# A change to a kernel

A Trainium2 kernel in raw Bass. Each change is traced through the code before it is run; then its result is given, and at the end why.

## The inputs

From the reference program:

~~~python
D_MODEL = 1024
BATCH = 1
SEQ = 512
DEPTH = 2
N_HEADS = D_MODEL // 128
HEAD_DIM = 64
ATTN_W = N_HEADS * 2 * HEAD_DIM
CONV_CH = D_MODEL
CONV_K = 31
D_FF = ((8 * D_MODEL // 3 + 255) // 256) * 256
NUM_BUCKETS = 32
MAX_DISTANCE = 128
Q_BLOCK = 128
N_BRANCH = 2
MIX_IN = 3 * ATTN_W + 2 * CONV_CH + N_BRANCH * D_MODEL
N_MOD = 9
EPS = 1e-6
kernel_name = "hybrid_diffattn_conformer_conv_macaron_adaln"
_drawn_inputs = setup_inputs
def setup_inputs(seed: int = 0) -> dict:
    key = jax.random.key(seed)
    ks = jax.random.split(key, 32)
    def nrm(k, shape, scale):
        return jax.random.normal(k, shape, jnp.float32) * scale
    def gain(k, shape):
        return 1.0 + 0.05 * jax.random.normal(k, shape, jnp.float32)
    L, D = DEPTH, D_MODEL
    return {
        "x": nrm(ks[0], (BATCH, SEQ, D), 1.0),
        "c": nrm(ks[1], (BATCH, D), 1.0),
        "ffn1_norm": gain(ks[2], (L, D)),
        "ffn1_w_in": nrm(ks[3], (L, D, 2 * D_FF), D ** -0.5),
        "ffn1_w_out": nrm(ks[4], (L, D_FF, D), D_FF ** -0.5),
        "mix_norm": gain(ks[5], (L, D)),
        "w_mix_in": nrm(ks[6], (L, D, MIX_IN), D ** -0.5),
        "lambda_q1": nrm(ks[7], (L, HEAD_DIM), 0.1),
        "lambda_k1": nrm(ks[8], (L, HEAD_DIM), 0.1),
        "lambda_q2": nrm(ks[9], (L, HEAD_DIM), 0.1),
        "lambda_k2": nrm(ks[10], (L, HEAD_DIM), 0.1),
        "subln_gain": gain(ks[11], (L, 2 * HEAD_DIM)),
        "w_attn_branch": nrm(ks[12], (L, ATTN_W, D), ATTN_W ** -0.5),
        "conv_dw": nrm(ks[13], (L, CONV_K, CONV_CH), CONV_K ** -0.5),
        "conv_dw_bias": nrm(ks[14], (L, CONV_CH), 0.02),
        "conv_ln_gain": gain(ks[15], (L, CONV_CH)),
        "conv_ln_bias": nrm(ks[16], (L, CONV_CH), 0.02),
        "w_conv_branch": nrm(ks[17], (L, CONV_CH, D), CONV_CH ** -0.5),
        "w_mix_out": nrm(ks[18], (L, D, D), D ** -0.5),
        "ffn2_norm": gain(ks[19], (L, D)),
        "ffn2_w_in": nrm(ks[20], (L, D, 2 * D_FF), D ** -0.5),
        "ffn2_w_out": nrm(ks[21], (L, D_FF, D), D_FF ** -0.5),
        "ada_w": nrm(ks[22], (L, D, N_MOD * D), 0.5 * D ** -0.5),
        "ada_b": nrm(ks[23], (L, N_MOD * D), 0.02),
        "rel_bias": nrm(ks[24], (N_HEADS, NUM_BUCKETS), 0.5),
        "final_norm": gain(ks[25], (D,)),
    }
def setup_inputs(seed=0):
    import zlib
    import numpy as np
    out = dict(_drawn_inputs(seed))
    spreads = {}
    factors = {'ffn1_norm': 5.051,
     'mix_norm': 4.316,
     'lambda_q1': 5.259,
     'lambda_k1': 59.56,
     'lambda_q2': 8.0,
     'lambda_k2': 8.0,
     'subln_gain': 6.356,
     'conv_dw_bias': 8.0,
     'conv_ln_gain': 6.245,
     'conv_ln_bias': 28.801,
     'ffn2_norm': 5.474}
    for name, (base, spread) in spreads.items():
        noise = np.random.default_rng([zlib.crc32(name.encode()), seed]).standard_normal(out[name].shape)
        drawn = base * np.exp(spread * noise) if base else spread * noise
        out[name] = __import__('jax').numpy.asarray(drawn.astype(out[name].dtype))
    for name, factor in factors.items():
        out[name] = (out[name] * factor).astype(out[name].dtype)
    return out
~~~

## The kernel

This version passes the check below. Parts that the changes do not touch are left out, as marked.

~~~python
import math
from contextlib import ExitStack
import numpy as np
import concourse.bass as bass
from concourse import mybir
from concourse.bass import ds
# ... lines 7 to 12 stand in the diff
TOK = 512
DEPTH = 2
HEADS = D // 128
HD = 64
# ... lines 17 to 23 left out
KT = D // P
FT = FF // P
QB = TOK // P
NMOD = 9
CHUNKS_IN = (3, 2)
CHUNKS_OUT = 4
# ... lines 30 to 38 stand in the diff
PH_USES = dict(ffn1_in=FT, ffn1_out=KT // 2, mix=3 * HEADS, gb=KT // 2, ab=KT // 2, brb=KT // 2, mo=KT // 2, ffn2_in=FT, ffn2_out=KT // 2)
def starts(sizes):
    out, at = {}, 0
# ... lines 42 to 45 left out
PAIR0, PAIRS = starts(PH_PAIRS)
USE0, USES = starts(PH_USES)
# ... lines 48 to 53 left out
UNITS = 3 * KT + KT
UNIT_NORM = (0, KT, UNITS - KT)
UNIT_LN = 2 * KT
# ... lines 57 to 63 stand in the diff
PC_DWB, PC_LNG, PC_LNB, PC_SUB, PC_ADA = 24, 32, 40, 48, 49
PC = PC_ADA + NMOD * KT
# ... lines 66 to 81 left out
def build(nc, a, onehot, out):
    ctx = ExitStack()
    names = {}
    def sem(name):
        if name not in names:
            names[name] = ctx.enter_context(nc.semaphore(name))
        return names[name]
    place = [(nc.sbuf_base + 31) // 32 * 32]
    def at(name, shape, dt, offset=None):
        size = int(np.prod(shape[1:])) * 4
        if offset is None:
            offset = place[0]
            place[0] += (size + 31) // 32 * 32
        assert offset + size <= nc.sbuf_usable_end - 64, name
        return nc.alloc_sbuf_tensor_at(name, shape, dt, offset=offset)
    KB = 1024
    X = at("x_res", [P, KT, TOK], F32)
    h0 = place[0]
    HHI = at("h_hi", [P, KT, TOK], F32R)
    HLO = at("h_lo", [P, KT, TOK], F32R)
# ... lines 102 to 104 left out
    whi = [at(f"w_hi{s}", [P, 8, P], F32R) for s in range(2)]
    wlo = [at(f"w_lo{s}", [P, 8, P], F32R) for s in range(2)]
# ... lines 107 to 110 left out
    T = [at(f"scaled{i}", [P, TOK], F32) for i in range(2)]
    JUNK = [at(f"row_junk{i}", [P, D], F32, t0 + i * 4 * KB) for i in range(2)]
    F = [at(f"full{i}", [P, TOK], F32) for i in range(2)]
    raw_at = place[0]
    ada_raw = [at(f"ada_raw{i}", [P, D], F32, None if i < 2 else r0 + 2 * FT * TOK * 4 + (i - 2) * 4 * KB)
# ... lines 116 to 127 stand in the diff
    PT = at("params", [P, DEPTH * PC], F32)
    PT2 = at("params2", [P, 2 * KT], F32)
    CA = at("c_act", [P, KT], F32)
    MODC = at("modulation", [P, DEPTH * NMOD * KT], F32)
# ... lines 132 to 134 left out
    SHP = at("shift_parts", [P, 3, KT, 2], F32R)
# ... lines 136 to 154 left out
    AOHI = at("ao_hi", [P, KT, TOK], F32R, r0)
    AOLO = at("ao_lo", [P, KT, TOK], F32R, r0 + 16 * KB)
    C = at("conv", [P, KT, TOK], F32, r0 + 32 * KB)
    CHI = at("conv_hi", [P, KT, TOK], F32R, r0 + 32 * KB)
    GA = at("gate_a", [P, KT, TOK], F32, r0 + 48 * KB)
    MHI = at("merged_hi", [P, KT, TOK], F32R, r0 + 48 * KB)
    MLO = at("merged_lo", [P, KT, TOK], F32R, r0)
    ph = r0 + 64 * KB
# ... lines 163 to 169 stand in the diff
    CLO = at("conv_lo", [P, KT, TOK], F32R, ph + 16 * KB)
    PR = [[at(f"probs{par}_{m}", [P, (3 + par) * P], F32, ph + 16 * KB + par * 3 * KB + m * (3 + par) * 512)
           for m in range(2)] for par in range(2)]
    z0 = ph + 23 * KB
    Z = at("glu", [P, TOK + 32], F32, z0)
    CAB = [at(f"conv_part{i}", [P, TOK], F32, z0 + 2176 + 2 * KB * i) for i in range(2)]
    ADA0 = at("ada_first", [P, KT, 2 * D], F32, r0)
    XS = at("x_rows", [P, QB, D], F32, r0 + 64 * KB)
# ... lines 178 to 185 left out
    ACC0 = at("ada_acc_first", [P, 2 * D], F32, raw_at)
# ... lines 187 to 189 left out
    bank = [ctx.enter_context(nc.psum_tensor(f"bank{i}", [P, TOK], F32)) for i in range(8)]
    G = bank[0:2]
    S = bank[2:4]
    TP = bank[4:6]
    O = bank[6]
    AUX = bank[7]
# ... lines 196 to 203 left out
    BD = nc.dram_tensor("bias_rows", [HEADS + 1, P * (TOK + P)], F32, kind="Internal")
# ... lines 205 to 215 left out
    w_used = [sem(f"w_used{s}") for s in range(2)]
    acc_read = [sem(f"acc_read{b}") for b in range(2)]
    @block.sync
    def _(sp):
        def slab(pair, slot, src, n=8):
# ... lines 221 to 256 left out
        for half in range(2):
            for t in range(QB):
                sp.wait_ge(sem("y_ready"), (half + 1) * KT // 2)
                c0 = half * (D // 2)
                sp.dma_start(out[0, t * P:(t + 1) * P, c0:c0 + D // 2], YO[:, t, c0:c0 + D // 2]).then_inc(sem("y_out"), 16)
        sp.wait_ge(sem("y_out"), 16 * 2 * QB)
        for s in range(2):
            sp.wait_ge(w_raw[s], 16 * (DEPTH * PAIRS + 1))
    @block.gpsimd
    def _(pool):
        pool.memset(ident[:, :], 0.0).then_inc(sem("ident0"), 1)
# ... lines 268 to 276 stand in the diff
        for k in range(KT):
            pool.dma_start(ADA0[:, k, D:2 * D], w_ada[:, k, D:2 * D]).then_inc(sem(f"ada0_scale{k}"), 16)
        for s in range(2):
            pool.wait_ge(w_raw[s], 16)
        for k in range(KT):
            pool.dma_start(ADA0[:, k, 0:D], w_ada[:, k, 0:D]).then_inc(sem(f"ada0_shift{k}"), 16)
        for l in range(DEPTH):
            for n, name in enumerate(("lambda_q1", "lambda_k1", "lambda_q2", "lambda_k2")):
                pool.dma_start(LV[:, l, n, :], bass.AP(a[name].tensor, l * HD, [[0, P], [1, HD]]))\
                    .then_inc(sem("lambda_in"), 16)
# ... lines 287 to 293 stand in the diff
                    .then_inc(sem(f"ada_in{k % 4}"), 16)
        pool.wait_ge(sem("ada0_step"), 2 * KT)
# ... lines 296 to 301 stand in the diff
            with pool.Fori(0, CHUNKS_OUT) as g:
                ada_chunk(l, g + (2 + CHUNKS_IN[0]), l * NMOD + CHUNK_SEQ["ffn1_out"] + g)
            pool.wait_ge(sem("minus_half"), 1)
            with pool.Fori(0, HEADS) as h:
# ... lines 306 to 315 left out
    def _(act):
        def w_hi_part(pair, slot, n=8):
            act.wait_ge(w_raw[slot], (pair + 1) * 16)
            act.wait_ge(w_used[slot], pair)
            act.activation(whi[slot][:, 0:n, :], raw[slot][:, 0:n, :], ACT.Copy).then_inc(w_hi[slot], 1)
        def root(aux, unit, scale=1.0):
# ... lines 322 to 327 left out
            act.wait_ge(sem("unit_lo"), u if first else u - 1)
# ... lines 329 to 353 left out
        for l in range(DEPTH):
# ... lines 355 to 361 stand in the diff
        for j in range(KT):
            act.wait_ge(sem("xp_ready"), j + 1)
            act.activation(X[:, j, :], bank[2 + j % 2][:, :], ACT.Copy).then_inc(sem("x_ready"), 1)
# ... lines 365 to 386 left out
        def load_bias_tile(h):
            src = BD[ds(h, 1), :]
            src = bass.AP(src.tensor, src.offset + (P - 1), [[TOK + P - 1, P], [1, TOK]])
            act.dma_start(BT[:, :], src).then_inc(sem("bt_in"), 16)
        for l in range(DEPTH):
            for w in range(2):
                n_in, n_out = f"ffn{w + 1}_in", f"ffn{w + 1}_out"
# ... lines 394 to 399 left out
                act.activation(T[0][:, :], F[1][:, :], ACT.Tanh, scale=0.5).then_inc(sem("g_tanh"), 1)
# ... lines 401 to 417 stand in the diff
                    act.wait_ge(sem("lam_dots"), 2 * DEPTH)
                    act.wait_ge(sem("br_again"), 16)
                    act.activation(lam_exp[:, :], lam_dot[:, :], ACT.Exp).then_inc(sem("lam_exps"), 1)
                with act.Fori(0, KT // 2) as i:
# ... lines 422 to 517 left out
                for j in range(KT):
# ... lines 519 to 522 left out
                    if j < KT // 2:
                        act.activation(GB[:, 2 * j, :], G[0][:, :], ACT.Tanh, scale=0.5).then_inc(acc_read[0], 1)
                    if j == 0:
                        weights(0, l * HEADS + HEADS - 1)
                        head_squares(l * HEADS + HEADS - 1)
# ... lines 528 to 536 stand in the diff
                        head_scale(l * HEADS + HEADS - 1)
                    if j == LN_MEAN:
                        act.wait_ge(sem("aux_ready"), l * AUXN + AUX_MEAN + 1)
                        act.activation(F[1][:, :], AUX[:, :], ACT.Copy).then_inc(sem("aux_read"), 1)
# ... lines 541 to 558 left out
    def _(dve):
        def w_lo_part(pair, slot, n=8):
            dve.wait_ge(w_hi[slot], pair + 1)
            dve.tensor_tensor(wlo[slot][:, 0:n, :], raw[slot][:, 0:n, :], whi[slot][:, 0:n, :].bitcast(F32),
                              ALU.subtract).then_inc(w_lo[slot], 1)
# ... lines 564 to 575 left out
            dve.wait_ge(sem("unit_lo"), u if first else u - 1)
            dve.scalar_tensor_tensor(out=T[b][:, :], in0=src, scalar=gain, in1=RSTD[:, :],
                                     op0=ALU.mult, op1=ALU.mult).then_inc(sem("unit_t"), 1)
        def unit_lo(u, b, lo, hi, shift=None):
# ... lines 580 to 585 left out
            ins.then_inc(sem("unit_lo"), 1)
        def unit_rest(u, b, lo, hi):
            dve.wait_ge(sem("unit_hi"), u + 1)
            dve.tensor_tensor(lo, F[b][:, :], hi.bitcast(F32), ALU.subtract).then_inc(sem("unit_lo"), 1)
# ... lines 590 to 640 left out
        def ada_step(seq, k):
            n = seq * KT + k
            dve.wait_ge(sem(f"ada_in{k % 4}"), (seq * (KT // 4) + (k // 4 + 1)) * 16)
            if k == 0:
                dve.wait_ge(sem("acc_parts"), seq)
                ins = dve.tensor_scalar(ACC[:, :], ada_raw[0][:, :], CA[:, 0:1], None, ALU.mult)
            else:
                dve.wait_ge(sem("ada_step"), n)
                ins = dve.scalar_tensor_tensor(out=ACC[:, :], in0=ada_raw[k % 4][:, :], scalar=CA[:, k:k + 1],
                                               in1=ACC[:, :], op0=ALU.mult, op1=ALU.add)
# ... lines 651 to 667 stand in the diff
        def gate_columns(l, k):
            return dve.tensor_scalar(GC[:, k, :], MODC[:, ds(l * (NMOD * KT) + (3 * k + 2) * KT, KT)],
                                     0.5 if k == 1 else 0.25, None, ALU.mult)
        dve.memset(TB[BUCKETS:BUCKETS + 1, :], FAR).then_inc(sem("tb_rows"), 1)
        clear_sum()
# ... lines 673 to 680 stand in the diff
        dve.tensor_copy(TBX[0:BUCKETS + 1, :, :], TB[0:BUCKETS + 1, :].unsqueeze(2).to_broadcast([BUCKETS + 1, HEADS, P // HEADS]))\
            .then_inc(sem("tbx_ready"), 1)
        def first_step(part, name, k):
            acc, cut = ACC0[:, part * D:(part + 1) * D], slice(part * D, (part + 1) * D)
            dve.wait_ge(sem(f"ada0_{name}{k}"), 16)
            if k == 0:
                dve.tensor_scalar(acc, ADA0[:, 0, cut], CA[:, 0:1], None, ALU.mult).then_inc(sem("ada0_step"), 1)
                return
            dve.wait_ge(sem("ada0_step"), (1 - part) * KT + k)
            dve.scalar_tensor_tensor(out=acc, in0=ADA0[:, k, cut], scalar=CA[:, k:k + 1], in1=acc,
                                     op0=ALU.mult, op1=ALU.add).then_inc(sem("ada0_step"), 1)
# ... lines 692 to 706 stand in the diff
        for j in range(KT):
# ... lines 708 to 715 stand in the diff
            for w in range(2):
                n_in, n_out = f"ffn{w + 1}_in", f"ffn{w + 1}_out"
                norm_units(l, 2 * w, l * PAIRS + PAIR0[n_in], (1.0, 1.0))
# ... lines 719 to 728 left out
                dve.wait_ge(sem("g_tanh"), f * FT + 1)
                dve.scalar_tensor_tensor(out=T[1][:, :], in0=T[0][:, :], scalar=1.0, in1=F[1][:, :],
                                         op0=ALU.add, op1=ALU.mult).then_inc(sem("first_t"), 1)
                w_lo_part(l * PAIRS + PAIR0[n_in] + 2, 0)
                dve.wait_ge(sem("first_t"), f + 1)
                dve.scalar_tensor_tensor(out=F[0][:, :], in0=SQ[:, :], scalar=wshift[:, 1:2], in1=T[1][:, :],
# ... lines 735 to 748 stand in the diff
                    w_lo_part(p + 1, 1)
# ... lines 750 to 775 stand in the diff
                    dve.wait_ge(sem("lam_exps"), 1)
# ... lines 777 to 785 left out
                    dve.wait_ge(sem("modc_ready"), (l + 1) * NMOD + 1)
# ... lines 787 to 790 left out
                    dve.wait_ge(sem("modc_ready"), l * NMOD + CHUNKS_IN[0] + 1)
# ... lines 792 to 796 left out
                with dve.Fori(0, KT // 2) as i:
                    for m in range(6):
# ... lines 799 to 806 stand in the diff
                            t = m // 3
                            update_x(p, m % 2, l * USES + USE0[n_out] + i, t, 2 * w, i * 2 + t)
# ... lines 809 to 813 left out
                        if w == 0:
                            for k in OUT_STEPS[m][1:]:
                                ada_step(seq, k)
# ... lines 817 to 823 stand in the diff
                dve.wait_ge(sem("modc_ready"), l * NMOD + CHUNKS_IN[0] + CHUNKS_OUT + 1)
# ... lines 825 to 861 left out
                def mix(h, first):
# ... lines 863 to 865 left out
                    def conv(lo, hi):
                        if not first:
                            taps(h - 1, lo, hi)
# ... lines 869 to 884 left out
                    def combine(i):
# ... lines 886 to 890 left out
                        dve.scalar_tensor_tensor(out=p0, in0=p1, scalar=rlam[:, par:par + 1], in1=p0,
                                                 op0=ALU.mult, op1=ALU.add).then_inc(sem("w_ready"), 1)
# ... lines 893 to 909 stand in the diff
                    combine(3)
                    conv(26, 28)
# ... lines 912 to 936 left out
                def centre(n):
                    dve.tensor_tensor(C[:, n, :], C[:, n, :], F[1][:, :], ALU.subtract).then_inc(sem("xc_ready"), 1)
                def add_ln(n):
                    dve.wait_ge(sem("lnsq"), l * KT + n + 1)
                    dve.wait_ge(sem("lnadd"), l * KT + n)
                    dve.tensor_tensor(SSUM[:, :], SSUM[:, :], (SQ, F[0])[n % 2][:, :], ALU.add).then_inc(sem("lnadd"), 1)
# ... lines 943 to 953 stand in the diff
                            taps(HEADS - 1, *LAST_TAPS[j, t])
                        if (j, t) == (LN_MEAN, 1):
                            chains(HEADS - 1)
                        if (j, t) == (LN_MEAN, 1):
# ... lines 958 to 962 left out
                        if (j, t) == (LN_MEAN + 1, 0):
                            add_ln(0)
                            centre(2)
                            add_ln(1)
# ... lines 967 to 982 stand in the diff
                            unit_scale(ul + n, n % 2, n == 0, C[:, n, :])
                        for n in units:
                            unit_rest(ul + n, n % 2, CLO[:, n, :], CHI[:, n, :])
# ... lines 986 to 992 stand in the diff
                                                 op0=ALU.add, op1=ALU.mult).then_inc(acc_read[t], 1)
# ... lines 994 to 999 stand in the diff
                clear_sum()
                with dve.Fori(0, KT // 2) as i:
                    for t in range(2):
                        p = l * PAIRS + PAIR0["mo"] + i
# ... lines 1004 to 1010 left out
            dve.wait_ge(sem("unit_lo"), DEPTH * UNITS)
# ... lines 1012 to 1016 left out
    def _(pe):
        def slab(pair, slot, acc, hi, lo, k0=0, n=8, first=True, last=True, ready=None, at=()):
            pe.wait_ge(w_hi[slot], pair + 1)
            pe.wait_ge(w_lo[slot], pair + 1)
            for k in range(n):
# ... lines 1022 to 1025 left out
                wh, wl = whi[slot][:, k, :], wlo[slot][:, k, :]
                pe.matmul(acc, wh, hi[:, k0 + k, :], start=first and k == 0, stop=False)
# ... lines 1028 to 1034 stand in the diff
                    at[k]()
                for slot, n in ((1, k - lag), (0, k)):
                    if not 0 <= n < KT:
                        continue
# ... lines 1039 to 1048 stand in the diff
                        pe.matmul(S[slot][:, 0:2], wh, SHP[:, shift, n, :], start=n == 0, stop=False)
                        pe.matmul(S[slot][:, 0:2], wl, SHP[:, shift, n, :], start=False, stop=n == KT - 1)
                    mm = pe.matmul(acc, wl, HHI[:, n, :], start=False, stop=n == KT - 1)
                    if n == KT - 1:
                        if not late:
                            mm.then_inc(w_used[slot], 1)
# ... lines 1055 to 1062 stand in the diff
                        wh, wl = whi[slot][:, n, :], wlo[slot][:, n, :]
                        pe.matmul(S[slot][:, 0:2], wh, SHP[:, shift, n, :], start=n == 0, stop=False)
                        mm = pe.matmul(S[slot][:, 0:2], wl, SHP[:, shift, n, :], start=False, stop=n == KT - 1)
                    mm.then_inc(w_used[slot], 1)
        def entry(l, k, name):
            n = l * 3 + k
            pair, use = l * PAIRS + PAIR0[name], l * USES + USE0[name]
            if n:
# ... lines 1071 to 1077 stand in the diff
        def norm_mean(aux, n8):
# ... lines 1079 to 1104 stand in the diff
        pe.transpose(TP[0][0:BUCKETS, 0:HEADS], TBR[0:HEADS, :], ident[0:HEADS, 0:HEADS]).then_inc(sem("tbp_ready"), 1)
        pe.wait_ge(sem("tbx_ready"), 1)
        wide = TBX[0:BUCKETS + 1, :, :].rearrange("b h c -> b (h c)")
        pe.matmul(TP[1][:, :], wide, OH[0:BUCKETS + 1, 0:TOK], start=True, stop=True)
        pe.matmul(TP[0][:, 0:P], wide, OH[0:BUCKETS + 1, TOK:TOK + P], start=True, stop=True).then_inc(sem("br_ready"), 1)
        for j in range(KT):
            if j >= 2:
                pe.wait_ge(sem("x_ready"), j - 1)
            for t in range(QB):
                if j == 0:
                    pe.wait_ge(sem(f"x_in{t}"), 16)
                mm = pe.transpose(bank[2 + j % 2][:, t * P:(t + 1) * P], XS[:, t, j * P:(j + 1) * P], ident[:, :])
# ... lines 1117 to 1119 left out
        for l in range(DEPTH):
            pe.transpose(TP[l][:, 0:PC], PV[l][0:PC, :], ident[0:PC, 0:PC]).then_inc(sem("ptp_ready"), 1)
        pe.wait_ge(sem("taps_in"), 16 * DEPTH)
        for l in range(DEPTH):
# ... lines 1124 to 1153 stand in the diff
                        seq = l * NMOD + CHUNK_SEQ[n_in] + g
                        for r in range(GROUP):
# ... lines 1156 to 1163 stand in the diff
                    seq = l * NMOD + CHUNK_SEQ[n_out] + i if w == 0 else None
                    for m in range(6):
                        t, g = m // 3, m % 3
                        if g == 0:
                            pe.wait_ge(acc_read[t], l * USES + USE0[n_out] + i)
                        k0 = sum(OUTG[:g])
                        pe.wait_ge(sem("s_lo"), (l * 2 + w) * FT + (k0 + OUTG[g]))
# ... lines 1171 to 1178 stand in the diff
                    si = hh * 4 + (QB - 1 - i)
                    pe.wait_ge(sem("w_ready"), si + 1)
# ... lines 1181 to 1184 left out
                    for j in range(i + 1):
                        mm = pe.transpose(TP[i % 2][:, j * P:(j + 1) * P], PR[i % 2][0][:, j * P:(j + 1) * P], ident[:, :])
                    mm.then_inc(sem("t_ready"), 1)
                def values(hh):
                    pe.wait_ge(sem("wt_ready"), hh * 4 + 4)
                    pe.wait_ge(sem("o_scaled"), hh * QB)
                    for t in range(QB):
                        for j in range(t + 1):
                            mm = pe.matmul(O[:, t * P:(t + 1) * P], WT[:, j, t * P:(t + 1) * P], V[:, j, :],
# ... lines 1194 to 1249 left out
                def branch(name, i, hi, lo, at=({}, {})):
                    for t in range(2):
                        pe.wait_ge(acc_read[t], l * USES + USE0[name] + i)
                        slab(l * PAIRS + PAIR0[name] + i, t, G[t][:, :], hi, lo, at=at[t])
# ... lines 1254 to 1256 left out
                with pe.Fori(2, LN_MEAN + 1) as i:
                    branch("gb", i, HHI, HLO)
                def conv_mean():
# ... lines 1260 to 1271 stand in the diff
                        pe.wait_ge(acc_read[t], l * USES + USE0["brb"] + i)
                        slab(l * PAIRS + PAIR0["brb"] + i, t, G[t][:, :], CHI, CLO,
                             ready=lambda k: pe.wait_ge(sem("unit_lo"), l * UNITS + UNIT_LN + k + 1))
                with pe.Fori(0, KT // 2) as i:
                    for t in range(2):
                        pe.wait_ge(acc_read[t], l * USES + USE0["mo"] + i)
                        slab(l * PAIRS + PAIR0["mo"] + i, t, G[t][:, :], MHI, MLO,
                             ready=lambda k: pe.wait_ge(sem("m_lo"), l * KT + k + 1))
# ... lines 1280 to 1308 left out
~~~

## The check

Each version is built for the chip and then run in the instruction-level simulator with its race detector on. The run must end, and the outputs must be finite and agree with the reference within bounds. A version can fail by a data race, a semaphore race, a deadlock, NaN or inf, wrong values, a read of memory that it has not written, or a refusal by the build. The simulator fills memory that was never written with NaN and refuses most reads of bytes that still belong to an earlier tile.

## Change 1, to the kernel above

~~~diff
--- before.py
+++ after.py
@@ -7,6 +7,7 @@
 F32 = mybir.dt.float32
 F32R = mybir.dt.float32r
 ACT = mybir.ActivationFunctionType
+AX = mybir.AxisListType
 ALU = mybir.AluOpType
 P = 128
 D = 1024
@@ -30,9 +31,8 @@
 CHUNK_SEQ = dict(ffn1_in=0, ffn1_out=3, ffn2_in=7)
 GROUP = 6
 GROUP_STEPS = ((0, 1), (2, 3), (4, 5), (6, 7), (), ())
-PEELED = 2
+PEELED = 3
 OUT_STEPS = ((0, 1), (2, 3), (4, 5), (6, 7), (), ())
-ROWS_MAX = 4
 OUTG = (8, 8, 6)
 assert sum(OUTG) == FT and DEPTH == 2 and PEELED + CHUNKS_IN[0] * GROUP <= FT
 PH_PAIRS = dict(ffn1_in=FT, ffn1_out=12, mix=3 * HEADS, gb=KT // 2, ab=KT // 2, brb=KT // 2, mo=KT // 2, ffn2_in=FT, ffn2_out=12)
@@ -57,7 +57,7 @@
 ZERO_FFN1, ZERO_CONV, ZERO_LN, ZERO_MO, ZERO_FFN2, ZEROS = 1, 2, 3, 4, 5, 5
 LN_MEAN, LN_VAR = 2, 4
 ENTRY_SPLITS = {2: 0, 3: 1}
-LN_SQUARES = {(2, 1): (0, 1), (3, 0): (2, 3), (3, 1): (4, 5, 6, 7)}
+LN_SQUARES = {(3, 0): (0, 1, 2, 3), (3, 1): (4, 5), (4, 0): (6, 7)}
 LN_UNITS = {(4, 1): (0,), (5, 0): (1, 2), (5, 1): (3,), (6, 0): (4, 5), (6, 1): (6,), (7, 0): (7,)}
 LAST_TAPS = {(0, 0): (0, 6), (0, 1): (6, 12), (1, 0): (12, 18), (1, 1): (18, 23), (2, 0): (23, 29), (2, 1): (29, CK)}
 PC_NORM = (0, 8, 16)
@@ -116,12 +116,10 @@
                for i in range(4)]
     acc0 = place[0]
     ACC = at("ada_acc", [P, D], F32)
-    mr0 = place[0]
-    MR = at("mod_rows", [P, TOK], F32)
-    ACCH = at("ada_acc_hi", [P, D], F32R, raw_at)
-    ACCL = at("ada_acc_lo", [P, D], F32R, raw_at + 4 * KB)
-    SELR = at("row_select_r", [P, 64 + ROWS_MAX - 1], F32R)
-    SEL = at("row_select", [P, 64 + ROWS_MAX - 1], F32)
+    OT = at("o_t", [P, TOK], F32)
+    ACCT = at("ada_acc_turned", [P, D], F32, raw_at)
+    RED = at("ada_group_sums", [P, D // 32], F32)
+    SELG = at("group_select", [P, P], F32)
     BT = at("bias_tile", [P, TOK], F32)
     ident = at("ident", [P, P], F32)
     invd = at("inv_d", [P, P], F32)
@@ -163,7 +161,6 @@
     QT = at("q_t", [P, TOK], F32, ph)
     KTT = at("k_t", [P, TOK], F32, ph + 2 * KB)
     VT = at("v_t", [P, TOK], F32, ph + 4 * KB)
-    OT = at("o_t", [P, TOK], F32, mr0)
     V = at("v", [P, QB, P], F32, ph + 6 * KB)
     WT = at("weights_t", [P, QB, TOK], F32, ph + 8 * KB)
     GB = at("gate_b", [P, KT, TOK], F32, ph)
@@ -268,9 +265,6 @@
         pool.memset(invd[:, :], 1.0 / D).then_inc(sem("consts"), 1)
         pool.memset(eps[:, :], EPS).then_inc(sem("consts"), 1)
         pool.memset(minus_half[:, :], -0.5).then_inc(sem("minus_half"), 1)
-        pool.memset(SEL[:, :], 0.0).then_inc(sem("sel0"), 1)
-        pool.wait_ge(sem("sel0"), 1)
-        pool.memset(SEL[:, ROWS_MAX - 1:ROWS_MAX], 1.0).then_inc(sem("consts"), 1)
         pool.wait_ge(sem("ident0"), 1)
         pool.affine_select(out=ident[:, :], in_=ident[:, :], compare_op=ALU.not_equal, fill=1.0, base=0,
                            pattern=[[-1, P]], channel_multiplier=1).then_inc(sem("consts"), 1)
@@ -287,7 +281,7 @@
         def ada_chunk(layer, m, seq):
             for k in range(KT):
                 if k < 4:
-                    pool.wait_ge(sem("mod_summed"), seq + 1)
+                    pool.wait_ge(sem("acc_parts"), seq)
                 else:
                     pool.wait_ge(sem("ada_step"), seq * KT + (k - 3))
                 pool.dma_start(ada_raw[k % 4][:, :], w_ada[:, ds(layer * KT + k, 1), ds(m * D, D)].rearrange("p o f -> p (o f)"))\
@@ -296,6 +290,7 @@
         pool.wait_ge(sem("lam_dots"), 2 * DEPTH)
         pool.wait_ge(sem("br_ready"), 1)
         pool.wait_ge(sem("br_out"), 16 * HEADS)
+        pool.wait_ge(sem("mod_summed"), 1)
         for l in range(DEPTH):
             with pool.Fori(0, CHUNKS_IN[0]) as g:
                 ada_chunk(l, g + 2, l * NMOD + g)
@@ -355,7 +350,7 @@
             act.dma_start(CWR[0:CK, l, :], a["conv_dw"][l, :, :]).then_inc(sem("taps_in"), 16)
         act.wait_ge(sem("pt_ready"), 1)
         act.activation(CA[:, :], PT2[:, KT:2 * KT], ACT.Silu).then_inc(sem("ca_ready"), 1)
-        act.wait_ge(sem("consts"), 4)
+        act.wait_ge(sem("consts"), 3)
         act.wait_ge(sem("br_ready"), 1)
         act.activation(BR[:, 0:TOK], TP[1][:, :], ACT.Copy).then_inc(sem("br_copied"), 1)
         act.activation(BR[:, TOK:TOK + P], TP[0][:, 0:P], ACT.Copy).then_inc(sem("br_copied"), 1)
@@ -401,17 +396,17 @@
                 w_hi_part(l * PAIRS + PAIR0[n_in] + 2, 0)
                 act.wait_ge(sem("first_s"), l * 2 + w + 1)
                 act.activation(SHI[:, 0, :], F[0][:, :], ACT.Copy).then_inc(sem("s_hi"), 1)
-                def ffn_tile(i, split=True):
+                def ffn_tile(i, split=True, gate=G[0]):
                     p = l * PAIRS + PAIR0[n_in] + i
                     u = l * USES + USE0[n_in] + i
                     if split:
                         w_hi_part(p + 1, 0)
                     act.wait_ge(acc_read[0], u)
-                    act.activation(T[0][:, :], G[0][:, :], ACT.Tanh, scale=0.5).then_inc(sem("g_tanh"), 1)
+                    act.activation(T[0][:, :], gate[:, :], ACT.Tanh, scale=0.5).then_inc(sem("g_tanh"), 1)
                     w_hi_part(p + 1, 1)
                     act.wait_ge(acc_read[1], u + 1)
                     act.activation(tile(SHI2, i), F[0][:, :], ACT.Copy).then_inc(sem("s_hi"), 1)
-                ffn_tile(1, False)
+                ffn_tile(1, False, TP[0])
                 with act.Fori(2, FT) as i:
                     ffn_tile(i)
                 if l == 0 and w == 0:
@@ -528,9 +523,9 @@
                     if j == 1:
                         head_hi(l * HEADS + HEADS - 1, AOHI[:, HEADS - 1, :])
                     conv_norm(j, 0)
+                    w_hi_part(p + 1, 1)
                     if j == LN_VAR:
                         root(l * AUXN + AUX_VAR, l * UNITS + UNIT_LN)
-                    w_hi_part(p + 1, 1)
                     if j < KT // 2:
                         act.activation(GB[:, 2 * j + 1, :], G[1][:, :], ACT.Tanh, scale=0.5).then_inc(acc_read[1], 1)
                     if j == 0:
@@ -651,17 +646,31 @@
             ins.then_inc(sem("ada_step"), 1)
         def chunk_parts(seq):
             dve.wait_ge(sem("ada_step"), (seq + 1) * KT)
-            dve.tensor_copy(ACCH[:, :], ACC[:, :]).then_inc(sem("acc_hi"), 1)
-            dve.wait_ge(sem("acc_hi"), seq + 1)
-            dve.tensor_tensor(ACCL[:, :], ACC[:, :], ACCH[:, :].bitcast(F32), ALU.subtract).then_inc(sem("acc_parts"), 1)
-        def mod_rows(turn):
+            dve.transpose(ACCT[:, :], ACC[:, :]).then_inc(sem("acc_turned"), 1)
+            dve.wait_ge(sem("acc_turned"), seq + 1)
+            dve.wait_ge(sem("mod_summed"), seq + 1)
+            dve.tensor_reduce(RED[:, :], ACCT[:, :].rearrange("p (b r) -> p b r", r=32), AX.X, ALU.add)\
+                .then_inc(sem("acc_parts"), 1)
+        def first_parts(part, n):
+            dve.wait_ge(sem("ada0_step"), (n + 1) * KT)
+            dve.transpose(ACC[:, :], ACC0[:, part * D:(part + 1) * D]).then_inc(sem("first_turned"), 1)
+            dve.wait_ge(sem("first_turned"), n + 1)
+            dve.wait_ge(sem("scale0_summed"), n)
+            dve.tensor_reduce(RED[:, :], ACC[:, :].rearrange("p (b r) -> p b r", r=32), AX.X, ALU.add)\
+                .then_inc(sem("first_parts"), 1)
+        def quarter_columns(c0):
+            for q in range(4):
+                quarter = slice(q * 32, (q + 1) * 32)
+                ins = dve.tensor_tensor(MODC[quarter, c0:c0 + KT], O[quarter, q:D // 32:4],
+                                        PT[quarter, PC_ADA + c0:PC_ADA + c0 + KT], ALU.add)
+            return ins
+        def chunk_columns(layer, hc, turn):
             dve.wait_ge(sem("mod_summed"), turn + 1)
-            dve.wait_ge(sem("mod_turned"), turn)
-            dve.tensor_copy(MR[0:64, :], O[0:64, :]).then_inc(sem("mod_copied"), 1)
-        def mod_columns(layer, hc, rows, turn):
-            dve.wait_ge(sem("mod_turned"), turn + 1)
-            dve.tensor_tensor(MODC[:, ds(layer * (NMOD * KT) + hc * 4, rows * 4)], O[:, 0:rows * 4],
-                              PT[:, ds(layer * PC + PC_ADA + hc * 4, rows * 4)], ALU.add).then_inc(sem("modc_ready"), 1)
+            for q in range(4):
+                quarter = slice(q * 32, (q + 1) * 32)
+                ins = dve.tensor_tensor(MODC[quarter, ds(layer * (NMOD * KT) + hc * 4, KT)], O[quarter, q:D // 32:4],
+                                        PT[quarter, ds(layer * PC + PC_ADA + hc * 4, KT)], ALU.add)
+            ins.then_inc(sem("modc_ready"), 1)
         def scale_columns(l, k):
             return dve.scalar_tensor_tensor(out=AC[:, k, :], in0=MODC[:, ds(l * (NMOD * KT) + (3 * k + 1) * KT, KT)],
                                             scalar=1.0, in1=PT[:, ds(l * PC + PC_NORM[k], KT)], op0=ALU.add, op1=ALU.mult)
@@ -673,8 +682,12 @@
         sum_cleared(1)
         dve.wait_ge(sem("ptp_ready"), 1)
         dve.tensor_copy(PT2[:, :], O[:, 0:2 * KT]).then_inc(sem("pt_ready"), 1)
-        dve.wait_ge(sem("consts"), 4)
-        dve.tensor_copy(SELR[:, :], SEL[:, :]).then_inc(sem("selr"), 1)
+        dve.wait_ge(sem("consts"), 3)
+        for q in range(4):
+            quarter = slice(q * 32, (q + 1) * 32)
+            ins = dve.tensor_copy(SELG[quarter, :].rearrange("r (q c) -> r q c", c=32),
+                                  ident[quarter, q * 32:(q + 1) * 32].unsqueeze(1).to_broadcast([32, 4, 32]))
+        ins.then_inc(sem("selg"), 1)
         dve.wait_ge(sem("tbp_ready"), 1)
         dve.tensor_scalar(TB[0:BUCKETS, :], TP[0][0:BUCKETS, 0:HEADS], -1.0, None, ALU.mult).then_inc(sem("tb_rows"), 1)
         dve.wait_ge(sem("tb_rows"), 2)
@@ -692,15 +705,14 @@
         dve.wait_ge(sem("ca_ready"), 1)
         for k in range(KT):
             first_step(1, "scale", k)
+        first_parts(1, 0)
         for l in range(DEPTH):
             dve.wait_ge(sem("ptp_ready"), l + 2)
             dve.tensor_copy(PT[:, l * PC:(l + 1) * PC], TP[l][:, 0:PC]).then_inc(sem("pt_ready"), 1)
         w_lo_part(0, 0)
+        w_lo_part(0, 1)
         dve.wait_ge(sem("scale0_summed"), 1)
-        dve.tensor_copy(MR[0:64, :], O[0:64, :]).then_inc(sem("scale0_copied"), 1)
-        w_lo_part(0, 1)
-        dve.wait_ge(sem("scale0_turned"), 1)
-        dve.tensor_tensor(MODC[:, KT:2 * KT], O[:, 0:KT], PT[:, PC_ADA + KT:PC_ADA + 2 * KT], ALU.add).then_inc(sem("scale0_ready"), 1)
+        quarter_columns(KT).then_inc(sem("scale0_ready"), 1)
         dve.wait_ge(sem("scale0_ready"), 1)
         scale_columns(0, 0).then_inc(sem("ac_ready"), 1)
         dve.wait_ge(sem("ac_ready"), 1)
@@ -708,8 +720,9 @@
             plain_lo(0, j)
         for k in range(KT):
             first_step(0, "shift", k)
-        mod_rows(0)
-        mod_columns(0, 0, 2, 0)
+        first_parts(0, 1)
+        dve.wait_ge(sem("mod_summed"), 1)
+        quarter_columns(0).then_inc(sem("modc_ready"), 1)
         dve.wait_ge(sem("modc_ready"), 1)
         shift_columns(0, 0)
         for l in range(DEPTH):
@@ -735,14 +748,14 @@
                                          op0=ALU.add, op1=ALU.mult).then_inc(sem("first_s"), 1)
                 dve.wait_ge(sem("s_hi"), f * FT + 1)
                 dve.tensor_tensor(SLO[:, 0, :], F[0][:, :], SHI[:, 0, :].bitcast(F32), ALU.subtract).then_inc(sem("s_lo"), 1)
-                def ffn_tile(i, seq=0, steps=(), split=True):
+                def ffn_tile(i, seq=0, steps=(), split=True, banks=G):
                     p = l * PAIRS + PAIR0[n_in] + i
                     u = l * USES + USE0[n_in] + i
                     if split:
                         w_lo_part(p + 1, 0)
                     dve.wait_ge(sem("g_tanh"), (l * 2 + w) * FT + i + 1)
                     dve.wait_ge(acc_read[1], u)
-                    dve.scalar_tensor_tensor(out=T[1][:, :], in0=T[0][:, :], scalar=1.0, in1=G[0][:, :],
+                    dve.scalar_tensor_tensor(out=T[1][:, :], in0=T[0][:, :], scalar=1.0, in1=banks[0][:, :],
                                              op0=ALU.add, op1=ALU.mult).then_inc(acc_read[0], 1)
                     for k in steps[:1]:
                         ada_step(seq, k)
@@ -750,26 +763,25 @@
                     dve.wait_ge(acc_read[0], u + 1)
                     dve.wait_ge(w_used[1], p + 1)
                     dve.wait_ge(sem("s_lo"), (l * 2 + w) * FT + i)
-                    dve.tensor_tensor(F[0][:, :], G[1][:, :], T[1][:, :], ALU.mult).then_inc(acc_read[1], 1)
+                    dve.tensor_tensor(F[0][:, :], banks[1][:, :], T[1][:, :], ALU.mult).then_inc(acc_read[1], 1)
                     dve.wait_ge(sem("s_hi"), (l * 2 + w) * FT + i + 1)
                     dve.tensor_tensor(tile(SLO2, i), F[0][:, :], tile(SHI2, i).bitcast(F32), ALU.subtract)\
                         .then_inc(sem("s_lo"), 1)
                     for k in steps[1:]:
                         ada_step(seq, k)
-                assert PEELED == 2
-                ffn_tile(1, split=False)
+                assert PEELED == 3
+                ffn_tile(1, split=False, banks=TP)
+                ffn_tile(2)
                 chunks = CHUNKS_IN[w] if w == 0 or l + 1 < DEPTH else 0
                 if chunks:
                     with dve.Fori(0, chunks) as g:
                         seq = l * NMOD + CHUNK_SEQ[n_in] + g
                         for r in range(GROUP):
-                            if r == 5:
-                                mod_rows(seq + 1)
                             ffn_tile(g * GROUP + (r + PEELED), seq, GROUP_STEPS[r])
                             if r == 3:
                                 chunk_parts(seq)
                             if r == 5:
-                                mod_columns(l + w, g * 2 + (0 if w else 4), 2, seq + 1)
+                                chunk_columns(l + w, g * 2 + (0 if w else 4), seq + 1)
                 with dve.Fori(PEELED + chunks * GROUP, FT) as i:
                     ffn_tile(i)
                 if l == 0 and w == 0:
@@ -799,8 +811,6 @@
                         p = l * PAIRS + PAIR0[n_out] + i * 3 + m // 2
                         if w == 0:
                             seq = l * NMOD + CHUNK_SEQ[n_out] + i
-                            if m == 5:
-                                mod_rows(seq + 1)
                             for k in OUT_STEPS[m][:1]:
                                 ada_step(seq, k)
                         if m % 3 == 2:
@@ -817,7 +827,7 @@
                             if m == 3:
                                 chunk_parts(seq)
                     if w == 0:
-                        mod_columns(l, i * 2 + (4 + 2 * CHUNKS_IN[0]), 2, seq + 1)
+                        chunk_columns(l, i * 2 + (4 + 2 * CHUNKS_IN[0]), seq + 1)
                 if w == 1:
                     continue
                 norm_units(l, 1, l * PAIRS + PAIR0["mix"], (-HD ** -0.5, 1.0))
@@ -893,17 +903,17 @@
                     conv(0, 8)
                     if not first:
                         w_lo_part(p + 1, 0)
-                    conv(8, 17)
+                    conv(8, 16)
                     if not first:
                         w_lo_part(p + 1, 1)
-                    conv(17, 22)
+                    conv(16, 21)
                     w_lo_part(p + 2, 0)
-                    conv(22, 25)
+                    conv(21, 23)
                     dve.wait_ge(sem("bt_in"), (hh + 1) * 16)
                     scores(3)
                     if not first:
                         head_lo(hh - 1, tile(AOLO2, h - 1), tile(AOHI2, h - 1))
-                    conv(25, 26)
+                    conv(23, 26)
                     scores(2)
                     row_scales(3)
                     w_lo_part(p + 2, 1)
@@ -943,11 +953,12 @@
                 for j in range(KT):
                     p = l * PAIRS + PAIR0["gb"] + j
                     for t in range(2):
-                        w_lo_part(p + 1, t)
                         if j >= KT // 2:
                             n = 2 * (j - KT // 2) + t
+                            dve.wait_ge(w_used[t], p + 1)
                             dve.scalar_tensor_tensor(out=GA[:, n, :], in0=GA[:, n, :], scalar=1.0, in1=G[t][:, :],
                                                      op0=ALU.add, op1=ALU.mult).then_inc(acc_read[t], 1)
+                        w_lo_part(p + 1, t)
                         if (j, t) == (1, 1):
                             head_lo(l * HEADS + HEADS - 1, AOLO[:, HEADS - 1, :], AOHI[:, HEADS - 1, :])
                         if (j, t) in LAST_TAPS:
@@ -967,16 +978,17 @@
                             centre(3)
                             add_ln(2)
                             add_ln(3)
-                        if (j, t) == (LN_MEAN + 1, 1):
                             centre(4)
                             centre(5)
+                        if (j, t) == (LN_MEAN + 1, 1):
                             add_ln(4)
                             centre(6)
                             add_ln(5)
                             centre(7)
+                        if (j, t) == (LN_VAR, 0):
                             add_ln(6)
                             add_ln(7)
-                        if (j, t) == (LN_VAR, 0):
+                        if (j, t) == (LN_VAR, 1):
                             reciprocal(l * AUXN + AUX_VAR, l * RSN + RS_VAR)
                         units = LN_UNITS.get((j, t), ())
                         for n in units:
@@ -986,7 +998,7 @@
                 with dve.Fori(0, KT // 2) as i:
                     for t in range(2):
                         j = i * 2 + t
-                        w_lo_part(l * PAIRS + PAIR0["brb"] + i + 1, t)
+                        dve.wait_ge(w_used[t], l * PAIRS + PAIR0["brb"] + i + 1)
                         if t == 0:
                             dve.wait_ge(acc_read[1], l * USES + USE0["brb"] + i)
                         dve.scalar_tensor_tensor(out=T[t][:, :], in0=tile(GB2, j), scalar=1.0, in1=G[t][:, :],
@@ -994,6 +1006,7 @@
                         dve.wait_ge(acc_read[t], l * USES + USE0["brb"] + i + 1)
                         dve.wait_ge(sem("m_lo"), l * KT + j)
                         dve.tensor_tensor(F[t][:, :], tile(GA2, j), T[t][:, :], ALU.add).then_inc(sem("merged"), 1)
+                        w_lo_part(l * PAIRS + PAIR0["brb"] + i + 1, t)
                         dve.wait_ge(sem("m_hi"), l * KT + j + 1)
                         dve.tensor_tensor(tile(MLO2, j), F[t][:, :], tile(MHI2, j).bitcast(F32), ALU.subtract)\
                             .then_inc(sem("m_lo"), 1)
@@ -1028,7 +1041,7 @@
                 pe.matmul(acc, wh, lo[:, k0 + k, :], start=False, stop=False)
                 mm = pe.matmul(acc, wl, hi[:, k0 + k, :], start=False, stop=last and k == n - 1)
             mm.then_inc(w_used[slot], 1)
-        def two_slabs(pair, use, ready, shift=None, at={}, late=False):
+        def two_slabs(pair, use, ready, shift=None, at={}, banks=G, late=False):
             lag = 4
             for k in range(KT + lag):
                 if k in at:
@@ -1039,10 +1052,11 @@
                     if n == 0:
                         pe.wait_ge(w_hi[slot], pair + 1)
                         pe.wait_ge(w_lo[slot], pair + 1)
-                        pe.wait_ge(acc_read[slot], use)
+                        if banks is G:
+                            pe.wait_ge(acc_read[slot], use)
                     if slot == 0:
                         ready(n)
-                    wh, wl, acc = whi[slot][:, n, :], wlo[slot][:, n, :], G[slot][:, :]
+                    wh, wl, acc = whi[slot][:, n, :], wlo[slot][:, n, :], banks[slot][:, :]
                     pe.matmul(acc, wh, HHI[:, n, :], start=n == 0, stop=False)
                     pe.matmul(acc, wh, HLO[:, n, :], start=False, stop=False)
                     if shift is not None and not late:
@@ -1055,8 +1069,8 @@
                     elif shift is not None and slot == 1:
                         mm.then_inc(sem("plain_read"), 1)
             if late:
-                mod_sum(0, ACC0, 2)
-                mod_turn(0, 2)
+                pe.wait_ge(sem("scale0_ready"), 1)
+                first_sum(1).then_inc(sem("mod_summed"), 1)
                 pe.wait_ge(sem("shift_parts"), 2)
                 for slot in range(2):
                     for n in range(KT):
@@ -1071,7 +1085,8 @@
                 pe.wait_ge(sem("shift_parts"), 2 * (n + 1))
             two_slabs(pair, use, lambda j: pe.wait_ge(sem("plain_lo"), n * KT + j + 1), k,
                       {3 if n else 8: lambda: norm_mean(l * AUXN + AUX_NORM[k], n * KT)}, late=n == 0)
-            two_slabs(pair + 1, use + 1, lambda j: pe.wait_ge(sem("unit_lo"), l * UNITS + UNIT_NORM[k] + j + 1))
+            two_slabs(pair + 1, use + 1, lambda j: pe.wait_ge(sem("unit_lo"), l * UNITS + UNIT_NORM[k] + j + 1),
+                      banks=G if name == "mix" else TP)
         def mean(aux, src):
             pe.wait_ge(sem("aux_read"), aux)
             pe.matmul(AUX[:, :], invd[:, :], src, start=True, stop=True).then_inc(sem("aux_ready"), 1)
@@ -1079,26 +1094,14 @@
             pe.wait_ge(sem("row_sums"), QB)
             pe.wait_ge(sem("ssum_add"), n8)
             mean(aux, SSUM[:, :])
-        def mod_sum(turn, src, rows):
-            pe.wait_ge(sem("ada0_step"), 2 * KT)
-            for r in range(rows):
-                mm = pe.matmul(O[0:64, :], SEL[:, ROWS_MAX - 1 - r:ROWS_MAX - 1 - r + 64],
-                               src[:, r * TOK:(r + 1) * TOK], start=(r == 0), stop=(r == rows - 1))
-            mm.then_inc(sem("mod_summed"), 1)
+        def first_sum(n):
+            pe.wait_ge(sem("first_parts"), n + 1)
+            return pe.matmul(O[:, 0:D // 32], SELG[:, :], RED[:, :], start=True, stop=True)
         def mod_sum_parts(turn):
             pe.wait_ge(sem("acc_parts"), turn)
             pe.wait_ge(sem("modc_ready"), turn)
-            for r in range(2):
-                one = SELR[:, ROWS_MAX - 1 - r:ROWS_MAX - 1 - r + 64]
-                pe.matmul(O[0:64, :], one, ACCH[:, r * TOK:(r + 1) * TOK], start=(r == 0), stop=False)
-                mm = pe.matmul(O[0:64, :], one, ACCL[:, r * TOK:(r + 1) * TOK], start=False, stop=(r == 1))
-            mm.then_inc(sem("mod_summed"), 1)
-        def mod_turn(turn, rows):
-            pe.wait_ge(sem("mod_copied"), turn + 1)
-            for q in range(4):
-                mm = pe.matmul(O[:, q:4 * rows:4], MR[0:64, q * P:(q + 1) * P], ident[0:64, 0:rows], start=True, stop=True)
-            mm.then_inc(sem("mod_turned"), 1)
-        pe.wait_ge(sem("consts"), 4)
+            pe.matmul(O[:, 0:D // 32], SELG[:, :], RED[:, :], start=True, stop=True).then_inc(sem("mod_summed"), 1)
+        pe.wait_ge(sem("consts"), 3)
         pe.wait_ge(sem("rows2_in"), 32)
         pe.transpose(O[:, 0:2 * KT], PV2[0:2 * KT, :], ident[0:2 * KT, 0:2 * KT]).then_inc(sem("ptp_ready"), 1)
         pe.wait_ge(sem("table_in"), 32)
@@ -1124,30 +1127,24 @@
             for h in range(HEADS):
                 mm = pe.transpose(G[l][:, h * CK:(h + 1) * CK], CWR[0:CK, l, h * P:(h + 1) * P], ident[0:CK, 0:CK])
             mm.then_inc(sem("tapsp_ready"), 1)
-        pe.wait_ge(sem("ada0_step"), KT)
-        for r in range(2):
-            mm = pe.matmul(O[0:64, :], SEL[:, ROWS_MAX - 1 - r:ROWS_MAX - 1 - r + 64],
-                           ACC0[:, D + r * TOK:D + (r + 1) * TOK], start=(r == 0), stop=(r == 1))
-        mm.then_inc(sem("scale0_summed"), 1)
-        pe.wait_ge(sem("scale0_copied"), 1)
-        for q in range(4):
-            mm = pe.matmul(O[:, q:KT:4], MR[0:64, q * P:(q + 1) * P], ident[0:64, 0:2], start=True, stop=True)
-        mm.then_inc(sem("scale0_turned"), 1)
+        pe.wait_ge(sem("pt_ready"), 1)
+        pe.wait_ge(sem("selg"), 1)
+        first_sum(0).then_inc(sem("scale0_summed"), 1)
         pe.wait_ge(sem("pt_ready"), 1 + DEPTH)
         pe.wait_ge(sem("cw_ready"), DEPTH)
-        pe.wait_ge(sem("selr"), 1)
         for l in range(DEPTH):
             pe.wait_ge(sem("o_scaled"), l * HEADS * QB)
             for w in range(2):
                 n_in, n_out = f"ffn{w + 1}_in", f"ffn{w + 1}_out"
-                def ffn_tile(i):
+                def ffn_tile(i, reads=0):
                     p = l * PAIRS + PAIR0[n_in] + i
-                    u = l * USES + USE0[n_in] + i
+                    u = l * USES + USE0[n_in] + i - reads
                     pe.wait_ge(acc_read[0], u)
                     slab(p, 0, G[0][:, :], HHI, HLO)
                     pe.wait_ge(acc_read[1], u)
                     slab(p, 1, G[1][:, :], HHI, HLO)
                 entry(l, 2 * w, n_in)
+                ffn_tile(2, reads=1)
                 chunks = CHUNKS_IN[w] if w == 0 or l + 1 < DEPTH else 0
                 if chunks:
                     with pe.Fori(0, chunks) as g:
@@ -1156,8 +1153,6 @@
                             ffn_tile(g * GROUP + (r + PEELED))
                             if r == 4:
                                 mod_sum_parts(seq + 1)
-                            if r == 5:
-                                mod_turn(seq + 1, 2)
                 with pe.Fori(PEELED + chunks * GROUP, FT) as i:
                     ffn_tile(i)
                 with pe.Fori(0, KT // 2) as i:
@@ -1171,8 +1166,6 @@
                         slab(l * PAIRS + PAIR0[n_out] + i * 3 + m // 2, m % 2, G[t][:, :], SHI, SLO,
                              k0, OUTG[g], g == 0, g == 2,
                              at={2: lambda: mod_sum_parts(seq + 1)} if w == 0 and m == 5 else {})
-                    if w == 0:
-                        mod_turn(seq + 1, 2)
                 if w == 1:
                     continue
                 def turn_weights(i, hh):
@@ -1260,12 +1253,13 @@
                     pe.wait_ge(sem("csum"), (l + 1) * KT)
                     pe.wait_ge(sem("ao_lo"), (l + 1) * HEADS)
                     mean(l * AUXN + AUX_MEAN, SSUM[:, :])
-                branch("gb", LN_MEAN + 1, HHI, HLO, ({7: conv_mean}, {}))
+                branch("gb", LN_MEAN + 1, HHI, HLO, ({}, {1: conv_mean}))
                 def conv_variance():
                     pe.wait_ge(sem("lnadd"), (l + 1) * KT)
                     mean(l * AUXN + AUX_VAR, SSUM[:, :])
-                branch("ab", 0, AOHI, AOLO, ({}, {3: conv_variance}))
-                with pe.Fori(1, KT // 2) as i:
+                branch("ab", 0, AOHI, AOLO)
+                branch("ab", 1, AOHI, AOLO, ({1: conv_variance}, {}))
+                with pe.Fori(2, KT // 2) as i:
                     branch("ab", i, AOHI, AOLO)
                 with pe.Fori(0, KT // 2) as i:
                     for t in range(2):
~~~

### Trace

1. Hunks in order.
   - Names: `AX` added; `PEELED` 2 to 3; `ROWS_MAX` gone; `LN_SQUARES` moved later.
   - Space: `MR`, `SEL`, `SELR`, `ACCH`, `ACCL` out; `OT` gets its own place; `ACCT` at `raw_at`; `RED` and `SELG` new.
   - Pool: one `consts` increment fewer; `ada_chunk` waits on `acc_parts`; new wait `mod_summed` 1.
   - ACT: tile 1's gate comes from `TP[0]`; `w_hi_part(p + 1, 1)` moves before `root`.
   - DVE: modulation sums by transpose and reduce (`ACC`, `ACCT`, `RED`, `O`); tile 1 reads `TP`; conv tap ranges, gate reads, LN steps and merge are reordered.
   - PE: `SELG` matmul into `O[:, 0:32]`; tile 1 into `TP`; tile 2 peeled; mean and variance moved later.

2. Is the arithmetic right? The Trainium skill (VectorE page) says the DVE transpose works in independent 32×32 blocks. So `ACCT[32a+i, 32b+j] = ACC[32a+j, 32b+i]`, and `RED[32a+i, b]` sums j. `SELG[r, 32q'+c]` copies the diagonal block of `ident`, so it is 1 where r mod 32 equals c. The matmul gives O[m, b] = the total of column 32b + (m mod 32). Column d = 128·col + 32q + i has b = 4·col + q. `O[quarter, q:D // 32:4]` starts at q with step 4: 8 entries, equal to KT. For q=3 they are b=3,7,…,31. The sums match `MODC`.

3. Operands. `RED` and `SELG` are both F32, K=128, M=128, N=32, inside one bank. The `tensor_tensor` reads one PSUM and one SBUF input in the same quadrant. `SELG` is filled on all four quarters before `selg`, and PE waits `selg` 1. `ident` is complete at `consts` 3: invd, eps and ident are the three remaining increments, and the three printed waits say 3.

4. Space. Out: 2048 + 288 + 288 = 2624 bytes. In: 2048 + 128 + 512 = 2688. Growth is 64 bytes; the total cannot be formed from the printed lines.

5. Prologue, bank `O`. PE transposes PV2 into `O`; DVE reads it into `PT2` and raises `pt_ready` 1; PE waits `pt_ready` 1 before `first_sum(0)`. DVE reads the sum after `scale0_summed`; PE waits `scale0_ready` 1 before `first_sum(1)`. DVE waits `mod_summed` 1, then raises `modc_ready` 1. `mod_sum_parts(1)` waits `modc_ready` 1. Every overwrite of `O` follows its read.

6. Prologue, `RED` and `ACC`. `first_parts(1, 0)` waits `ada0_step` 8, transposes, waits `first_turned` 1, reduces. `first_parts(0, 1)` comes after DVE has waited `scale0_summed` 1, which implies PE read `RED` and the first reduce ended. `chunk_parts(0)` waits `mod_summed` 1 before rewriting `RED`. `ada_step(0, 0)` writes `ACC` after `mod_summed` 1, which follows `first_parts` 2.
   `ACC` is now written before the bias rows and parameters are finished, earlier than the old first write in `ada_step`. The name `acc0` marks its start, and no printed line uses it. If a left-out line puts a startup buffer there, the early write could meet it; those lines are not shown, so nothing is claimed.

7. Could pool overwrite `ACC0` or `ACCT`? `ACC0` covers `ada_raw[0]` and `[1]`. Pool waits `mod_summed` 1, after both transposes of `ACC0`. For chunk seq, `acc_parts >= seq` means the reduce of chunk seq−1 has read `ACCT`; k=0 of seq 1 needs `acc_parts` 1. DMAs 4 to 7 still wait `ada_step`. `chunk_parts` writes `ACCT` over `ada_raw[0]` after `ada_step` (seq+1)·8, so step 4 has read it, and the next load waits for `acc_parts`.

8. Can the startup lock? DVE passes `first_parts(1, 0)` on its own steps, takes `ptp_ready`, does both `w_lo_part(0, ·)`, and then waits `scale0_summed`. PE's `first_sum(0)` needs only `pt_ready` 1, `selg` and `first_parts` 1, all earlier on DVE. In the late part PE has finished both plain slabs before `first_sum(1)`; DVE writes every `plain_lo` before the shift steps. No cycle.

9. Tile 1 in `TP` has no `acc_read` wait. What frees `TP`? In layer 0, PE waits `pt_ready` 3, after DVE's copies out of `TP[l]`. In ffn2, `values` waits `wt_ready` for each head, and that follows the turned weights' reads. In layer 1, the last use was ffn2's tile 1, whose reads PE met through later `acc_read` waits. The readers wait too: ACT's `w_hi_part(PAIR0 + 2, 0)` needs `w_used[0]` PAIR0+2, past tile 1's slab 0; DVE waits `w_used[1]` p+1.

10. Tile 2: `reads=1` makes the wait use+1, so tile 0 has left `G`; tile 1 never stood there. Tile 3 waits use+3, so tile 2 has been read. The trips agree: PE, DVE and ACT all reach tile 21. With three chunks, groups are 3 to 20 and the tail is 21; with two, the tail starts at 15.

11. A group, seq 0: `chunk_parts` after r=3; PE sums after slab r=4, waiting `acc_parts` 1 and `modc_ready` 1; DVE at r=5 waits `mod_summed` 2. PE's r=4 slab needs only what DVE did at r=3. In the out loop, DVE sums at m=3 and PE at m=5, k=2; `chunk_columns` follows the six m. Column bases: g·2+4 is chunk g+2; 10+2i is chunk 5+i, matching pool's `g + 5`.

12. Conv taps: 0–8, 8–16, 16–21, 21–23, 23–26, 26–28 leave no gap.

13. Mean: it now runs in gb tile 3, t=1, k=1. ACT waits for it at the end of j=2. That slab needs `w_hi[1]`, `w_lo[1]` and `acc_read[1]` from j=2. ACT's conversion and tanh precede its wait; DVE's `w_lo_part` opens (2,1), and `chains` precedes the next block. No cycle appears.

14. LN squares. At (3,0) DVE runs add 0, centre 2, add 1, centre 3, add 2, add 3, centres 4 and 5; ACT's squares 0 to 3 fit, given centres 0 and 1 at (2,1), whose lines are left out. At (3,1): squares 4 and 5 against add 4, centre 6, add 5, centre 7. At (4,0): squares 6 and 7, adds 6 and 7.

15. Variance: PE at ab 1, t=0, k=1 waits `lnadd` 8, reached at DVE (4,0). The slab needs `w_lo[0]`, also at (4,0), and `acc_read[0]`, raised by the GA read there. ACT's `root` sits at j=4, now after `w_hi_part(p + 1, 1)`, which needs only slab j=4. DVE's `reciprocal` at (4,1) stands before unit 0 in the same trip. The chain runs forward.

16. Gate and merge reads: the old `w_lo_part` covered the matmul's end through `w_hi`; the new `dve.wait_ge(w_used[t], p + 1)` states it directly, and so does `brb + i + 1`. The moved `w_lo_part` comes before the `m_hi` wait. ACT's conversion could not wait on `merged` in the old order, so nothing new closes a loop.

17. Weighing: no printed line shows a fault. The riskiest new access is tile 1's unguarded write of `TP`, closed at startup by `pe.wait_ge(sem("pt_ready"), 1 + DEPTH)` and later by `wt_ready` and `acc_read`. What remains open is the unseen use of `acc0`, which would show as a race, and the 64 bytes of space. The forecast is a pass.

Verdict before the run: it passes the check (chance of passing: 70 in 100).

### Result

The version failed with a data race.

~~~text
RaceCondition: Single-core race (core 0)
READ(params_79) without proper synchronization with prior op WRITE(params_79) which is DVE instruction #20, but this READ is only synchronized with DVE instructions through #19.
Prior Instruction I-2957 : DVE TensorCopy wait:S[ptp_ready]>=2 out=[dt.float32@params_79_set:[[242, 128], [1, 121]]] in=[dt.float32@bank4_set:[[512, 128], [1, 121]]]  update:S[pt_ready]++1
Current Instruction I-2965 : DVE TensorTensor wait:S[scale0_summed]>=1 out=[dt.float32@modulation_82_set+8:[[144, 32], [1, 8]]] in=[dt.float32@bank6_set:[[512, 32], [4, 8]], dt.float32@params_79_set+57:[[242, 32], [1, 8]]] op=AluOpType.add 
~~~

## Trying a fix

The message says that a DVE TensorTensor, held only by `scale0_summed` 1, reads `params` while the DVE copy of `TP[0]` into `PT` (DVE instruction #20) may be unfinished; the proof reaches #19. PE raises `scale0_summed` after `first_parts` 1, and DVE issues that reduce before both `PT` copies. Queue order does not complete a copy. The old code waited `scale0_turned`, which PE raised after `scale0_copied`, a DVE copy behind the `PT` copies. Replacing that round trip by `quarter_columns(KT)` removed the link. A repair can be a wait counting the copies themselves: `pt_ready` is 1 for `PT2` plus `DEPTH`. Waiting for 1 + `DEPTH` before the first `PT` read also covers `scale_columns`, `quarter_columns(0)` and layer 1's reads in `chunk_columns`, whose `mod_summed` waits come later.

~~~diff
--- before.py
+++ after.py
@@ -713,4 +713,5 @@
         w_lo_part(0, 1)
         dve.wait_ge(sem("scale0_summed"), 1)
+        dve.wait_ge(sem("pt_ready"), 1 + DEPTH)
         quarter_columns(KT).then_inc(sem("scale0_ready"), 1)
         dve.wait_ge(sem("scale0_ready"), 1)
~~~

The wait for `pt_ready` 3 makes both `PT` copies complete before any quarter reads them. All three increments come from earlier DVE copies, so it cannot close a cycle, and PE already waits for the same count. No space or count changes. What remains is a second fault that the early stop hid: a left-out startup buffer at `acc0` under the early `ACC` writes, or an ordering in the reordered LN steps. The printed waits hold there, so a pass is likelier. Chance of passing: 77 in 100.

The patched version passed the check.

The run confirms that the added wait for `pt_ready` orders the `PT` copies before the read, and that neither `acc0` nor the moved LN steps hid a second reported fault; the patched version was not run on a chip. The patch adds the order that the check found missing; no run showed that a chip needs it. It keeps every part of the change and gives up only issuing the first `PT` read before both copies complete. The run needs no other place mended.

## Why change 1 failed

The deciding rule, taken from the message: program order on DVE does not order a read after a write; a semaphore chain or an explicit drain must. `scale0_summed` gives no such chain, since the DVE increments that PE's `first_sum(0)` waits for, `first_parts` 1, `selg` 1 and `pt_ready` 1 (the `PT2` copy), all come from operations before the `PT` copies, and PE takes `pt_ready` 3 after that matmul. Before the change the `scale0_copied` and `scale0_turned` round trip protected these lines.

On a chip (not run), the VectorE page measures stale reads between consecutive operations and says one intervening DVE operation removes them. Here the second PT copy and two `w_lo_part` subtractions intervene, so likely only the checker objects.

The trace in hindsight. No step asked what orders the `PT` write before its new read. Step 5 followed only `O` through `quarter_columns`; step 3 called the second input "one SBUF input" and checked its quadrant alone. Step 8 listed the sequence, "takes `ptp_ready`, does both `w_lo_part(0, ·)`, and then waits `scale0_summed`", but tested it only for a deadlock, so DVE's issue order was left to stand for completion order.

The removed block, printed in the diff, showed the loss: its waits for `scale0_copied` and `scale0_turned` also covered the earlier DVE writes, and no step of the trace names either wait.

Step 17's "no printed line shows a fault" is false, since the copy, the read and the waits between them are all printed, and so is its forecast of a pass. It ranked the wrong access as riskiest. The patched version passed with its `TP` writes and its use of `acc0` and of the 64 bytes unchanged, so those suspicions were not borne out by the check.

To carry over. When a change removes a round trip between engines, list every earlier write that its final wait covered, and for each operand of the instruction behind the new wait name the semaphore that covers its writer, even when the writer is on the same VectorE queue.
